# One YOCO step: Mamba-2 layer, shared keys and values, dilated attention

A Trainium2 kernel in Tile, and a series of changes to it. Each change is traced through the code, then its result is given.

The kernel projects 544 token columns (512 prompt, 32 sample) with weights and activations split into high and low float32r parts, then runs a causal convolution and a chunked state-space layer over four head groups. A second half projects keys and values, and eight heads attend over three dilated groups before the output projection. Projection tiles are Python generators: `run(n)` advances a filler by up to `n` steps between the stages of the state-space or attention units, so code order depends on step counts. Large activations share 13 slab slots of tag `s`, short-lived tiles share four slots of tag `t`, and PSUM is divided into three `pj` and five `ss` banks. Tile orders engines and DMAs by semaphores from the reads and writes it has seen in code order.

## The inputs

The reference program's inputs, by name, type and shape:

~~~text
x_prompt: float32 [1, 512, 1024]
x_sample: float32 [8, 4, 1024]
state_ssm: float32 [1, 8, 32, 64, 128]
state_conv: float32 [1, 8, 3, 3072]
cache_kv: float32 [8, 1024, 2, 8, 128]
a_norm: float32 [1, 1024]
a_w_in: float32 [1, 1024, 5152]
a_conv_w: float32 [1, 4, 3072]
a_conv_b: float32 [1, 3072]
a_dt_bias: float32 [1, 32]
a_A_log: float32 [1, 32]
a_D: float32 [1, 32]
a_gate_norm: float32 [1, 2048]
a_w_out: float32 [1, 2048, 1024]
rel_bias: float32 [32, 24]
kv_norm: float32 [1024]
w_kv: float32 [1024, 2048]
b_norm: float32 [1, 1024]
b_w_in: float32 [1, 1024, 4096]
b_w_out: float32 [1, 1024, 1024]
final_norm: float32 [1024]
~~~

## The kernel

This version passes the check below. Parts that the changes do not touch are left out, as marked.

~~~python
import math
from contextlib import ExitStack
import numpy as np
import concourse.bacc as bacc
import concourse.bass as bass
import concourse.tile as tile
from concourse import mybir
from concourse._compat import with_exitstack
from concourse.masks import make_identity
F32 = mybir.dt.float32
F32R = mybir.dt.float32r
AF = mybir.ActivationFunctionType
ALU = mybir.AluOpType
AX = mybir.AxisListType
D = 1024
SEQ = 512
NB = 8
TS = 4
T = SEQ + NB * TS
HA = 256
HB = T - HA
KD = D // 128
NH = 32
HP = 64
NG = 4
NST = 128
INNER = 2048
CONV = 3072
NCT = CONV // 128
ATH = 8
PAST = 1024
NU = 640
SK = NU + TS
V0N = 32 * 63
V1N = 160
VN = V0N + 2 * V1N
EPS = 1e-5
NEG = -1e30
SLAB = 13
Z_AT = {1: range(2, 4), 2: range(4, 6), 3: range(6, 16)}
IN_ORDER = []
for _g in range(4):
    IN_ORDER += [("x", 16 + _g), ("x", 20 + _g)] + [("x", 4 * _g + _i) for _i in range(4)]
    if _g == 0:
        IN_ORDER[3:3] = [("z", 0), ("z", 1)]
    IN_ORDER += [("z", _i) for _i in Z_AT.get(_g, ())]
OCN, SKIP = 2, 1
POOL_A = (0, 1, 2, 3)
POOL_B = (0, 1, 2)
PRO, OFF, PACE = 9, 8, (57, 62, 64, 44)
LA, FA, FB = 2, 14, 15
def _bucket(dist):
    n = np.maximum(dist, 0)
    nf = np.maximum(n, 1).astype(np.float32)
    large = 16 + (np.log(nf / np.float32(16.0)) / np.float32(math.log(2048 / 16)) * np.float32(16.0)).astype(np.int32)
    return np.where(n < 16, n, np.minimum(large, 31))
# ... lines 57 to 64 left out
def _union():
    low = np.arange(512)
    return np.concatenate([low[low % 16 < TS], np.arange(512, PAST)])
def _bias_one_hots():
# ... lines 69 to 81 left out
    for dil, nw in ((1, 128), (4, 128), (16, 128)):
        for t in range(TS):
            dd = PAST + t - pos
            smp.append(_one_hot(dd, (dd >= 0) & (dd % dil == 0) & (dd // dil <= nw)))
    return np.concatenate(parts, 1), np.stack(smp, 1)
def _consts():
# ... lines 88 to 106 left out
def tile_yoco_step(
    ctx: ExitStack,
    tc: tile.TileContext,
    xT, w_in, w_dt, w_out, wkv, wb, wo, gains, convp, dconst, dskip, sconv, s0, ck, cv,
    rel, ohp, ohs, cst, seg,
    yT, kvT, convT, ssmP, ssmS,
):
    nc = tc.nc
    dma = nc.sync.dma_start
    pinned = [False]
    def pin(ins):
        if pinned[0]:
            tc.keep_in_program_order(ins)
    hold = tc.keep_in_program_order
    def mm(*a, **k):
        pin(nc.tensor.matmul(*a, **k))
    def transpose(*a):
        pin(nc.tensor.transpose(*a))
    const = ctx.enter_context(tc.tile_pool(name="const", bufs=1))
    slab = ctx.enter_context(tc.tile_pool(name="slab", bufs=SLAB))
    wpool = ctx.enter_context(tc.tile_pool(name="wpool", bufs=2))
    psum = ctx.enter_context(tc.tile_pool(name="psum", bufs=1, space=bass.MemoryType.PSUM))
    dram = ctx.enter_context(tc.tile_pool(name="dram", bufs=1, space=bass.MemoryType.DRAM))
    def half(name, dt=F32, shape=(128, 4, T)):
        return slab.tile(list(shape), dt, name=name, tag="s")
    def pj(name, cols=512):
        return psum.tile([128, cols], F32, name=name, tag="pj", bufs=3)
    def pss(name, shape=(128, 512)):
        return psum.tile(list(shape), F32, name=name, tag="ss", bufs=5)
    def f32(ap):
        return ap.bitcast(F32)
    x_t = [half("x0"), half("x1")]
    gn = const.tile([128, 56], F32, name="gn")
    dma(gn, gains)
    dma(x_t[0][:, :, 0:HA], xT[:, 0:4, 0:HA])
    g_a, g_gate, g_kv, g_b, g_f = gn[:, 0:8], gn[:, 8:24], gn[:, 24:32], gn[:, 32:40], gn[:, 40:48]
    ident = const.tile([128, 128], F32, name="ident")
    make_identity(nc, ident)
    ones = const.tile([128, 128], F32, name="ones")
    nc.vector.memset(ones, 1.0)
    inv = const.tile([128, 2], F32, name="inv")
    nc.vector.memset(inv[:, 0:1], 1.0 / D)
    nc.vector.memset(inv[:, 1:2], 0.25 / INNER)
    inv_d, inv_i = inv[:, 0:1], inv[:, 1:2]
    epst = const.tile([128, 1], F32, name="epst")
    nc.vector.memset(epst, EPS)
    warm = const.tile([128, 1], F32, name="warm")
    nc.scalar.activation(warm, epst, AF.Sqrt)
    csts = const.tile([128, 166], F32, name="csts")
    nc.gpsimd.dma_start(csts, cst)
    tri, smask, sel, hls = csts[:, 0:128], csts[:, 128:144], csts[:, 144:160], csts[:, 160:166]
    def fetch_w(src):
        raw = wpool.tile([128, 8, 128], F32, name="wraw", bufs=3)
        dma(raw, src)
        return raw
    def split_w(raw, both=None, lo_eng=nc.vector, fixed=False):
        if both is None:
            hi = wpool.tile([128, 8, 128], F32R, name="whi", bufs=2)
            lo = wpool.tile([128, 8, 128], F32R, name="wlo", bufs=2)
# ... lines 166 to 173 left out
    def load_w(src, both=None, lo_eng=nc.vector):
        raw = fetch_w(src)
        with tc.high_priority():
            return split_w(raw, both, lo_eng)
    def hi_lo_rows(out, src, c, rows=128):
        nc.scalar.activation(out, src, AF.Copy, scale=hls[0:rows, c + 1:c + 2])
        nc.vector.scalar_tensor_tensor(out, src, hls[0:rows, c:c + 1], f32(out), op0=ALU.mult, op1=ALU.add)
# ... lines 181 to 195 left out
    def full(*a, **k):
        for _ in proj_steps(*a, **k):
            pass
    BLK = (0, 128, 256, 384, T - 128)
    def ms_add(ms, sq, inv, first, last):
        for b, c0 in enumerate(BLK):
            mm(ms[:, b:b + 1], sq[:, c0:c0 + 128], inv, start=first and b == 0, stop=last, skip_group_check=True)
    def rstd_of(ms):
        sd = const.tile([128, 5], F32, name="sd", bufs=2)
# ... lines 205 to 215 left out
        rs = const.tile([128, T], F32, name="rstd", tag="rstd", bufs=2)
# ... lines 217 to 219 left out
    def rstd_fin(ms, n, b0s, dg, scale=1.0, later=False, keep=lambda ins: ins):
        nb = len(b0s)
        sd = const.tile([128, 5], F32, name="sd", bufs=2)
        keep(nc.scalar.activation(sd[:, 0:nb], ms[:, 0:nb], AF.Sqrt, bias=epst, scale=scale))
        keep(nc.vector.reciprocal(sd[:, 0:nb], sd[:, 0:nb]))
        for b, b0 in enumerate(b0s):
            w = min(128, n - 128 * b)
            keep(nc.vector.tensor_scalar(dg[:, 128 * b:128 * b + w], ident[:, 128 - w:128], sd[:, b:b + 1], None,
                                         op0=ALU.mult))
# ... lines 229 to 233 left out
    h1d = dram.tile([128, KD, T], F32, name="h1d")
    bvd = dram.tile([8, 32, VN], F32, name="bvd")
    bsd = dram.tile([8, 3, TS, SK], F32, name="bsd")
    acd = dram.tile([128, 128], F32, name="acd")
    ecd = dram.tile([128, 128], F32, name="ecd")
    asd = dram.tile([NH, 32], F32, name="asd")
    esd = dram.tile([NH, 32], F32, name="esd")
    eld = dram.tile([12, NH], F32, name="eld")
    vnd = dram.tile([NB, TS, ATH, 128], F32, name="vnd")
    def dap(t, off, ap):
        a = t[:]
        return bass.AP(tensor=a.tensor, offset=a.offset + off, ap=ap)
    actx = ExitStack()
    wk = actx.enter_context(tc.tile_pool(name="wk_a", bufs=2))
    ac = actx.enter_context(tc.tile_pool(name="ac", bufs=1))
    def tt(name, cols=T):
        return wk.tile([128, cols], F32, name=name, tag="t", bufs=4)
    x_h = [half("xh0", F32R), half("xh1", F32R)]
    x_l = [half("xl0", F32R), half("xl1", F32R)]
    w_raw = [fetch_w(w_in[0])]
    dma(x_t[1][:, :, 0:HA], xT[:, 4:8, 0:HA])
    w_raw.append(fetch_w(w_in[1]))
    for i in range(2):
        dma(x_t[i][:, :, HA:T], xT[:, 4 * i:4 * i + 4, HA:T])
    w_raw.append(fetch_w(w_in[2]))
    wd = wk.tile([128, 8, 32], F32, name="wd", bufs=1)
    dma(wd, w_dt)
    dcs = ac.tile([128, 2], F32, name="dcs")
    dma(dcs, dconst)
    tm = half("tm").rearrange("p a b -> p (a b)")
    segm = tm[:, 0:136]
    dma(segm, seg)
    cvp = ac.tile([128, NCT, 5], F32, name="cvp")
    dma(cvp, convp)
    scv = ac.tile([128, NCT, NB, 3], F32, name="scv")
    dma(scv, sconv)
    dsk = ac.tile([128, 16], F32, name="dsk")
    dma(dsk, dskip)
    cvo = ac.tile([128, NCT, 27], F32, name="cvo")
    sqx = [half("sqx0"), half("sqx1")]
    def x_square(i, c0, c1):
        hold(nc.scalar.activation(sqx[i][:, :, c0:c1], x_t[i][:, :, c0:c1], AF.Square))
    def x_sum(i, c0, c1):
        sq = sqx[i][:, :, c0:c1]
        hold(nc.vector.tensor_tensor(sq[:, 0:2], sq[:, 0:2], sq[:, 2:4], op=ALU.add))
        hold(nc.vector.tensor_tensor(sq[:, 0], sq[:, 0], sq[:, 1], op=ALU.add))
    def x_means(ms, i, c0, c1, one=False):
        n = c1 - c0
        b0s = [min(128 * b, n - 128) for b in range((n + 127) // 128)]
        for b, b0 in enumerate(b0s):
            mm(ms[:, b:b + 1], sqx[i][:, 0, c0 + b0:c0 + b0 + 128], inv_d, start=i + b == 0, stop=one or i == 1,
               skip_group_check=True)
        return ms, n, b0s
    def evac(o, p, rs):
        if rs is None:
# ... lines 289 to 291 left out
    def by_row(t, c0):
        return t[:, c0:c0 + NB * TS].rearrange("p (b c) -> p b c", c=TS)
    def conv_in(ti, pa, rs=None):
        cb = tt("cb", 3 + SEQ + NB * 7)
        cs = cb[:, 3 + SEQ:].rearrange("p (b c) -> p b c", c=7)
        nc.gpsimd.memset(cb[:, 0:3], 0.0)
        nc.gpsimd.tensor_copy(cs[:, :, 0:3], scv[:, ti])
        evac(cb[:, 3:3 + HA], pa[:, 0:HA], None if rs is None else rs[:, 0:HA])
        return cb, cs
    def conv_in2(cbs, pb, rs=None):
        cb, cs = cbs
        evac(cb[:, 3 + HA:3 + SEQ], pb[:, 0:SEQ - HA], None if rs is None else rs[:, HA:SEQ])
        evac(cs[:, :, 3:7], by_row(pb, SEQ - HA), None if rs is None else by_row(rs, SEQ))
    first = [16, 20, 0]
    def part(t, k, c0, c1):
        return t[k // 4][:, k % 4, c0:c1]
# ... lines 308 to 321 left out
    def x_low(c0, c1, pool):
        for k in range(KD):
            hold((nc.gpsimd if k in pool else nc.vector).tensor_tensor(
                part(x_l, k, c0, c1), part(x_t, k, c0, c1), f32(part(x_h, k, c0, c1)), op=ALU.subtract))
    def passes(p, w, c0, c1, one=True, two=True, low_last=False):
        hi, lo = w
        o = p[:, 0:c1 - c0]
        second, third = ((lo, x_h), (hi, x_l)) if low_last else ((hi, x_l), (lo, x_h))
        for k in range(KD if one else 0):
            mm(o, hi[:, k, :], part(x_h, k, c0, c1), start=k == 0, stop=False)
            mm(o, second[0][:, k, :], part(second[1], k, c0, c1), start=False, stop=False)
        for k in range(KD if two else 0):
            mm(o, third[0][:, k, :], part(third[1], k, c0, c1), start=False, stop=k == KD - 1)
# ... lines 335 to 340 left out
    rs_x = const.tile([128, T], F32, name="rstd", tag="rstd", bufs=2)
# ... lines 342 to 392 left out
    tok = ac.tile([128, 6, 3, NH], F32, name="tok")
    dec = ac.tile([128, 12, NH], F32, name="dec")
    nega = ac.tile([128, 1], F32, name="nega")
    dp = [None]
    def dt_proj():
        dp[0] = pss("dp")
        for k in range(KD):
            for j in range(4):
                xk = x_t[k // 4][:, k % 4, :]
                o = dp[0][32 * j:32 * j + 32]
                mm(o[:, 0:128], wd[:, k, :], xk[:, 128 * j:128 * j + 128], start=k == 0, stop=False, skip_group_check=True)
                mm(o[:, 128:136], wd[:, k, :], xk[:, SEQ + 8 * j:SEQ + 8 * j + 8], start=False, stop=k == KD - 1,
                   skip_group_check=True)
    def dt_chain():
        nc.vector.tensor_scalar(t0, dp[0][:, 0:136], dcs[:, 0:1], None, op0=ALU.add)
        nc.vector.scalar_tensor_tensor(t1, t0, -1.0, t0, op0=ALU.mult, op1=ALU.min)
        nc.scalar.activation(t2, t1, AF.Exp)
        tc.keep_in_program_order(nc.scalar.activation(nega, dcs[:, 1:2], AF.Exp))
        nc.vector.tensor_scalar(t3, t2, 1.0, None, op0=ALU.add)
        nc.scalar.activation(t1, t3, AF.Ln)
        nc.vector.tensor_scalar(t3, t3, -1.0, 1e-30, op0=ALU.add, op1=ALU.max)
        nc.vector.reciprocal(t3, t3)
        nc.vector.tensor_tensor(t1, t1, t2, op=ALU.mult)
        nc.vector.tensor_tensor(t1, t1, t3, op=ALU.mult)
        nc.vector.tensor_scalar(t3, t2, -0.5, 1.0, op0=ALU.mult, op1=ALU.add)
        nc.vector.tensor_tensor(t3, t3, t2, op=ALU.mult)
        nc.vector.tensor_tensor(t1, t1, t3, op=ALU.max)
        nc.vector.scalar_tensor_tensor(t0, t0, 0.0, t1, op0=ALU.max, op1=ALU.add)
        nc.vector.tensor_scalar(t1, t0, nega, -1.0, op0=ALU.mult, op1=ALU.mult)
        nc.vector.tensor_tensor_scan(t2, segm, t1, 0.0, op0=ALU.mult, op1=ALU.add)
        nc.scalar.activation(t3, t2, AF.Exp)
        for c0, n, w in ((0, 1, 128), (128, 2, TS)):
            v = t2[:, c0:c0 + n * w].rearrange("p (n w) -> p n w", w=w)
            o = t4[:, c0:c0 + n * w].rearrange("p (n w) -> p n w", w=w)
            nc.vector.tensor_tensor(o, v[:, :, w - 1:w].to_broadcast([128, n, w]), v, op=ALU.subtract)
        nc.scalar.activation(t4, t4, AF.Exp)
        nc.vector.tensor_tensor(t4, t4, t0, op=ALU.mult)
        dma(acd, t2[:, 0:128])
        dma(ecd, t3[:, 0:128])
        for j in range(4):
            rows = slice(32 * j, 32 * j + 32)
            dma(asd[:, 8 * j:8 * j + 8], t2[rows, 128:136])
            dma(esd[:, 8 * j:8 * j + 8], t3[rows, 128:136])
            dma(dap(eld, (4 + 2 * j) * NH, [[1, NH], [NH, 2]]), t3[rows, 131:136:4])
        dma(dap(eld, 0, [[1, 128], [1, 1]]), t3[:, 127:128])
        dma(dec, dap(eld, 0, [[0, 128], [1, 12 * NH]]))
        nc.gpsimd.memset(pads, 0.0)
        for i, s in enumerate((t2, t0, t4)):
            for r in range(2):
                thrice(pads[:, i, 64 * r:64 * r + 64].rearrange("p (b c) -> p b c", c=32), s[:, 128:136])
# ... lines 443 to 456 left out
    def conv(ti, pa, pb, out):
        cbs = conv_in(ti, pa)
        conv_in2(cbs, pb)
        conv_out(ti, cbs, out)
    def conv_out(ti, cbs, out):
        cb, cs = cbs
        nc.gpsimd.tensor_copy(cvo[:, ti, 0:3], cb[:, SEQ:SEQ + 3])
        nc.gpsimd.tensor_copy(cvo[:, ti, 3:27].rearrange("p (b c) -> p b c", c=3), cs[:, :, 4:7])
        n = SEQ + NB * 7
        o = tt("co", n)
        nc.scalar.activation(o, cb[:, 0:n], AF.Identity, scale=cvp[:, ti, 0:1], bias=cvp[:, ti, 4:5])
        for k in range(1, 4):
            nc.vector.scalar_tensor_tensor(o, cb[:, k:k + n], cvp[:, ti, k:k + 1], o, op0=ALU.mult, op1=ALU.add)
        th = cb[:, 0:n]
        nc.scalar.activation(th, o, AF.Tanh)
        nc.vector.scalar_tensor_tensor(out[:, 0:SEQ], th[:, 0:SEQ], 1.0, o[:, 0:SEQ], op0=ALU.add, op1=ALU.mult)
        nc.vector.scalar_tensor_tensor(out[:, SEQ:T].rearrange("p (b c) -> p b c", c=TS), samp(th), 1.0, samp(o),
                                       op0=ALU.add, op1=ALU.mult)
# ... lines 475 to 477 left out
    def bc(ap, n):
        return ap[:, :, None].to_broadcast([ap.shape[0], ap.shape[1], n])
    BT, CT = half("BT"), half("CT")
# ... lines 481 to 483 left out
    ssq = ac.tile([128, T], F32, name="ssq")
    def conv_dst(ti):
        if ti >= 16:
            return (BT if ti < 20 else CT)[:, ti % 4, :]
        if ti % 4 == 0:
            xs_t[ti // 4] = half("xs")
        return xs_t[ti // 4][:, ti % 4, :]
    def conv_tile(ti, w):
        pa, pb = pj("pa"), pj("pb")
        yield from proj_steps(pa, [w], x_h, x_l, 0, HA)
        yield from proj_steps(pb, [w], x_h, x_l, HA, T)
        conv(ti, pa[:, 0:HA], pb[:, 0:HB], conv_dst(ti))
    def z_part(g, i, th, p, c0, c1):
        p = p[:, 0:c1 - c0]
        nc.scalar.activation(th[:, c0:c1], p, AF.Tanh, scale=0.5)
        nc.vector.scalar_tensor_tensor(uz_t[g][:, i, c0:c1], th[:, c0:c1], 1.0, p, op0=ALU.add, op1=ALU.mult)
    def z_tile(zi, w):
        g, i = zi // 4, zi % 4
        if i == 0:
            uz_t[g] = half("uz")
        th = tt("zth")
        for c0, c1 in ((0, HA), (HA, T)):
            p = pj("pa" if c0 == 0 else "pb")
            yield from proj_steps(p, [w], x_h, x_l, c0, c1)
            z_part(g, i, th, p, c0, c1)
        z_done[g] = i + 1
        if g in v_done:
# ... lines 511 to 519 left out
    def gate_mul_a(g, i):
        vi, uz = v_t[g][:, i, :], uz_t[g][:, i, :]
        last = g == 3
        (nc.vector if last else nc.gpsimd).tensor_tensor(vi, vi, uz, op=ALU.mult)
        if g == 0 and i == 0:
            nc.scalar.activation(ssq, vi, AF.Square)
            return
        sq = tt("sq")
        nc.scalar.activation(sq, vi, AF.Square)
        nc.gpsimd.tensor_tensor(ssq, ssq, sq, op=ALU.add)
    grp = {}
    def ssm_chunk(g, c):
        if c == 0:
            v_t[g] = half("v")
            grp[g] = {"st": None}
        xs, v, G = xs_t[g], v_t[g], grp[g]
        hs = slice(8 * g, 8 * g + 8)
        cc = slice(c * 128, (c + 1) * 128)
        m_t = wk.tile([128, 8, 128], F32, name="m", bufs=2)
        dma(m_t, dap(acd, (32 * c + 8 * g) * 128, [[0, 128], [128, 8], [1, 128]]))
        for h in range(8):
            nc.scalar.activation(m_t[:, h, :], m_t[:, h, :], AF.Relu, scale=-1.0,
                                 bias=tok[:, c, 0, 8 * g + h:8 * g + h + 1])
        nc.scalar.activation(m_t, m_t, AF.Exp, scale=-1.0)
        cbp = pss("cbp")
        transpose(cbp[:, 128:256], BT[:, g, cc], ident)
        mm(cbp[:, 0:128], BT[:, g, cc], CT[:, g, cc], start=True, stop=True)
        xp = pss("xp", (128, 4, 128))
        for i in range(4):
            transpose(xp[:, i, :], xs[:, i, cc], ident)
        bt = wk.tile([128, 128], F32, name="btok")
        nc.scalar.copy(bt, cbp[:, 128:256])
        xph = xp.rearrange("p a (h d) -> p (a h) d", d=HP)
        xdt = wk.tile([128, 8, HP], F32, name="xdt", tag="xd", bufs=3)
        nc.vector.tensor_tensor(xdt, xph, bc(tok[:, c, 1, hs], HP), op=ALU.mult)
        xdd = wk.tile([128, 8, HP], F32, name="xdd", tag="xd", bufs=3)
        nc.vector.tensor_tensor(xdd, xph, bc(tok[:, c, 2, hs], HP), op=ALU.mult)
        cbm = wk.tile([128, 128], F32, name="cbm")
        nc.vector.tensor_tensor(cbm, cbp[:, 0:128], tri, op=ALU.mult)
        nc.vector.tensor_tensor(m_t, m_t, cbm[:, None, :].to_broadcast([128, 8, 128]), op=ALU.mult)
        ea = None
        if c:
            ea = wk.tile([128, 4, 128], F32, name="ea", bufs=1)
            for s in range(2):
                dma(ea[64 * s:64 * s + 64], dap(ecd, (32 * c + 8 * g + s) * 128, [[0, 64], [256, 4], [1, 128]]))
        yield
        csp = pss("csp", (128, 8, HP))
        mm(csp.rearrange("p a b -> p (a b)"), bt, xdd.rearrange("p a b -> p (a b)"), start=True, stop=True)
        st = G["st"]
        sn = wk.tile([128, 8, HP], F32, name="st")
        if c:
            nc.gpsimd.tensor_tensor(sn, st, bc(dec[:, c, hs], HP), op=ALU.mult)
            nc.vector.tensor_tensor(sn, csp, sn, op=ALU.add)
            yo = pss("yo", (128, 4, 128))
            for i in range(4):
                mm(yo[:, i, :], st[:, 2 * i:2 * i + 2, :].rearrange("p a b -> p (a b)"), CT[:, g, cc],
                   start=True, stop=True)
            nc.vector.tensor_tensor(ea, yo, ea, op=ALU.mult)
        else:
            nc.scalar.copy(sn, csp)
        G["st"] = sn
        yd = pss("yd", (128, 4, 128))
        for i in range(4):
            for s in range(2):
                mm(yd[64 * s:64 * s + 64, i, :], xdt[:, 2 * i + s, :], m_t[:, 2 * i + s, :], start=True, stop=True)
        if c == 0:
            nc.scalar.copy(v[:, :, cc], yd)
        else:
            nc.vector.tensor_tensor(v[:, :, cc], yd, ea, op=ALU.add)
        if c == 3:
            nc.scalar.dma_start(ssmP[:, 512 * g:512 * g + 512], sn.rearrange("p a b -> p (a b)"))
    def ssm_quad(g, q):
        xs, v, G = xs_t[g], v_t[g], grp[g]
        hs = slice(8 * g, 8 * g + 8)
        if q == 0:
            bp = wk.tile([128, 2, 4, 32], F32, name="bp", bufs=1)
            cp = wk.tile([128, 2, 4, 32], F32, name="cp", bufs=1)
# ... lines 597 to 601 left out
            as_ = wk.tile([128, 8, 32], F32, name="as", bufs=1)
            dma(as_, dap(asd, 8 * g * 32, [[0, 128], [32, 8], [1, 32]]))
            es = wk.tile([128, 4, 32], F32, name="es", bufs=1)
# ... lines 605 to 610 left out
        for jp in range(2):
            s_t.append(wk.tile([128, 2, 512], F32, name="s0", bufs=2))
            dma(s_t[jp], s0[g, :, 4 * q + 2 * jp:4 * q + 2 * jp + 2, :])
        xpd = wk.tile([128, 4, 4, 32], F32, name="xpd", bufs=1)
# ... lines 615 to 627 left out
        bt = wk.tile([128, 128], F32R, name="btr", bufs=1)
        hi_lo_rows(bt, cbp[:, 128:256], 0)
        cbm = wk.tile([128, 16], F32, name="cbs")
        with tc.high_priority():
            nc.vector.tensor_tensor(cbm, cbp[:, 0:16], smask, op=ALU.mult)
        yos = wk.tile([128, 512], F32, name="yos", bufs=1)
        nc.scalar.copy(yos, yo)
        xph = xp.rearrange("p a (h d) -> p (a h) d", d=HP)
        xdt = wk.tile([128, 8, HP], F32, name="xdt", tag="xd", bufs=3)
        with tc.high_priority():
            nc.vector.tensor_tensor(xdt, xph, bc(tok[:, 4 + q, 1, hs], HP), op=ALU.mult)
        xdd = wk.tile([128, 8, HP], F32, name="xdd", tag="xd", bufs=3)
        with tc.high_priority():
            nc.vector.tensor_tensor(xdd, xph, bc(tok[:, 4 + q, 2, hs], HP), op=ALU.mult)
        xr = wk.tile([128, 8, HP], F32R, name="xr", bufs=1)
        hi_lo_rows(xr, xdd, 2)
        ms = wk.tile([128, 8, 16], F32, name="ms")
# ... lines 645 to 660 left out
        tmp = wk.tile([128, 4, 4, TS], F32, name="ytmp")
# ... lines 662 to 677 left out
    def v_split(g, i):
        gg = g_gate[:, 4 * g + i:4 * g + i + 1]
        if i == 0:
            v_h[g], v_l[g] = half("vh", F32R), half("vl", F32R)
        nc.scalar.activation(v_h[g][:, i, :], v_t[g][:, i, :], AF.Copy, scale=gg)
        nc.vector.scalar_tensor_tensor(v_l[g][:, i, :], v_t[g][:, i, :], gg, f32(v_h[g][:, i, :]),
                                       op0=ALU.mult, op1=ALU.subtract)
    v_h, v_l = [None] * 4, [None] * 4
    def filler_a():
        nxt = load_w(w_in[5])
        for i, (kind, t) in enumerate(IN_ORDER):
            if i < 5:
                continue
            w = nxt
            if i + 1 < len(IN_ORDER):
                nxt = load_w(w_in[i + 1])
            yield from (conv_tile if kind == "x" else z_tile)(t, w)
            if kind == "x" and t == 3:
                yield from tok_transposes()
            if kind == "z" and t in (13, 14):
                for j in range(4):
                    v_split(t - 13, j)
    def run(n):
        for _ in range(n):
            if next(fill, 0) == 0:
                return
    units = [(f, (g, i)) for g in range(4) for f, i in
             ((ssm_chunk, 0), (ssm_chunk, 1), (ssm_quad, 0), (ssm_chunk, 2), (ssm_chunk, 3), (ssm_quad, 1))]
    conv_in2(cbs[2], pb2, rs_x)
    uz_t[0] = half("uz")
    ths = half("zth")
    th = [ths[:, 0, :], ths[:, 1, :]]
    dt_proj()
    for c0, c1 in ((0, HA), (HA, T)):
        for i in range(2):
            p = pj("pa")
            passes(p, w_more[i], c0, c1, low_last=True)
            with tc.high_priority():
                z_part(0, i, th[i], p, c0, c1)
        if c0 == 0:
            conv_out(first[0], cbs[0], conv_dst(first[0]))
            dt_chain()
            conv_out(first[1], cbs[1], conv_dst(first[1]))
    conv_out(first[2], cbs[2], conv_dst(first[2]))
    z_done[0] = 2
    fill = filler_a()
    run((PRO - 5) * 48 + OFF)
    live = []
    for u in range(len(units) + 1):
        pace = PACE[min(u, len(units) - 1) // 6]
        if u < len(units):
            live.append(units[u][0](*units[u][1]))
            next(live[u])
        run(pace // 2)
        if u:
            next(live[u - 1], 0)
            run(pace - pace // 2)
            next(live[u - 1], 0)
            if u == len(units):
                run(10000)
            if u % 6 == 0:
# ... lines 739 to 743 left out
    for g in (2, 3):
        for i in range(4):
            v_split(g, i)
    ms = pss("ms")
    actx.close()
    bctx = ExitStack()
    wk = bctx.enter_context(tc.tile_pool(name="wk_b", bufs=2))
    h1 = [wk.tile([128, 4, T], F32, name=f"h1_{i}", bufs=1) for i in range(2)]
    def perm(ap, n):
        return ap.rearrange("p (n i r) -> p n r i", n=n, r=4)
    def blk(ap, n):
        return ap.rearrange("p (n r i) -> p n r i", n=n, r=4)
    h_h = [half("hh0", F32R), half("hh1", F32R)]
    h_l = [half("hl0", F32R), half("hl1", F32R)]
    hss = wk.tile([128, T], F32, name="hss", bufs=1)
    def h1_tile(m, pa, pb):
        xk = wk.tile([128, T], F32, name="xk", bufs=2)
        dma(xk, xT[:, m, :])
        hm = h1[m // 4][:, m % 4, :]
        nc.vector.tensor_tensor(blk(hm[:, 0:HA], 2), perm(pa[:, 0:HA], 2), perm(rs_v[:, 0:HA], 2), op=ALU.mult)
        nc.vector.tensor_tensor(blk(hm[:, HA:SEQ], 2), perm(pb[:, 0:SEQ - HA], 2), perm(rs_v[:, HA:SEQ], 2), op=ALU.mult)
        nc.vector.tensor_tensor(hm[:, SEQ:T], pb[:, SEQ - HA:HB], rs_v[:, SEQ:T], op=ALU.mult)
        nc.vector.tensor_tensor(blk(hm[:, 0:SEQ], 4), blk(hm[:, 0:SEQ], 4), perm(xk[:, 0:SEQ], 4), op=ALU.add)
        nc.vector.tensor_tensor(hm[:, SEQ:T], hm[:, SEQ:T], xk[:, SEQ:T], op=ALU.add)
        hh, hl = h_h[m // 4][:, m % 4, :], h_l[m // 4][:, m % 4, :]
        nc.scalar.activation(hh, hm, AF.Copy, scale=g_kv[:, m:m + 1])
        nc.vector.scalar_tensor_tensor(hl, hm, g_kv[:, m:m + 1], f32(hh), op0=ALU.mult, op1=ALU.subtract)
        if m == 0:
            nc.scalar.activation(hss, hm, AF.Square)
            return
        sq = wk.tile([128, T], F32, name="sqb", bufs=2)
        nc.scalar.activation(sq, hm, AF.Square)
        (nc.gpsimd if m < KD - 1 else nc.vector).tensor_tensor(hss, hss, sq, op=ALU.add)
    def load_out(m):
        return [load_w(w_out[m, :, 0:8, :]), load_w(w_out[m, :, 8:16, :])]
    def bias_tables():
        rl = wk.tile([66, 96], F32, name="rl", tag="tv", bufs=1)
        relt = wk.tile([66, 96], F32R, name="relt", bufs=1)
        for i in range(2):
            dma(rl[33 * i:33 * i + 33, :], rel.rearrange("p a b -> p (a b)"))
        hi_lo_rows(relt, rl, 4, 66)
        relt = relt.rearrange("p (a b) -> p a b", a=3)
        def hot(t_, src):
            for i in range(2):
                nc.gpsimd.dma_start(t_[33 * i:33 * i + 33], src)
        def fetch(q):
            oh = wk.tile([66, 2 * SK], F32R, name="oh", tag="tb", bufs=2)
            if q < 2:
                oh = oh[:, 0:VN // 2]
                hot(oh, ohp[:, q * (VN // 2):(q + 1) * (VN // 2)])
            elif q < 8:
                oh = oh.rearrange("p (a b) -> p a b", a=2)
                hot(oh, ohs[:, 2 * q - 4:2 * q - 2, :])
            return oh
        nxt = fetch(0)
        yield
        for q in range(8):
            oh, nxt = nxt, fetch(q + 1)
            if q < 2:
                ov = wk.tile([32, VN // 2], F32, name="ov", tag="tv", bufs=1)
                c = 0
                while c < VN // 2:
                    a = q * (VN // 2) + c
                    g, end = (0, V0N) if a < V0N else (1, V0N + V1N) if a < V0N + V1N else (2, VN)
                    n = min(504, end - a, VN // 2 - c)
                    bp_ = pss("bvp")
                    mm(bp_[0:32, 0:n], relt[:, g, :], oh[:, c:c + n], start=True, stop=True)
                    nc.vector.tensor_copy(ov[:, c:c + n], bp_[0:32, 0:n])
                    c += n
                    yield
                dma(bvd[:, :, q * (VN // 2):(q + 1) * (VN // 2)], ov[0:8, None, :].to_broadcast([8, 32, VN // 2]))
                continue
            bsr = wk.tile([32, 2, SK], F32, name="bsr", tag="tv", bufs=1)
            g, t = divmod(2 * q - 4, TS)
            for i in range(2):
                b0, b1 = pss("bs0"), pss("bs1")
                mm(b0[0:32, 0:512], relt[:, g, :], oh[:, i, 0:512], start=True, stop=True)
                mm(b1[0:32, 0:SK - 512], relt[:, g, :], oh[:, i, 512:SK], start=True, stop=True)
                nc.vector.tensor_copy(bsr[:, i, 0:512], b0[0:32])
                nc.scalar.copy(bsr[:, i, 512:SK], b1[0:32, 0:SK - 512])
                yield
            dma(bsd[:, g, t:t + 2, :], bsr[0:8])
# ... lines 826 to 828 left out
    for m in range(KD):
        w = nxt
        pa, pb = pj("pa"), pj("pb")
        if m == 0:
            full(pa, w, v_h, v_l, 0, HA, 0, 12)
            full(pb, w, v_h, v_l, HA, T, 0, 12)
            full(pa, w, v_h, v_l, 0, HA, 12, 15)
            full(pb, w, v_h, v_l, HA, T, 12, 15)
            ms_add(ms, ssq, inv_i, True, True)
            full(pa, w, v_h, v_l, 0, HA, 15)
            full(pb, w, v_h, v_l, HA, T, 15)
            nxt = load_out(1)
            prev = pa, pb
            continue
        if m == 1:
            full(pa, w, v_h, v_l, 0, HA, 0, 5)
            rs_v = rstd_of(ms)
            h1_tile(0, *prev)
            full(pa, w, v_h, v_l, 0, HA, 5)
        else:
            full(pa, w, v_h, v_l, 0, HA)
        if m + 1 < KD:
            nxt = load_out(m + 1)
        full(pb, w, v_h, v_l, HA, T)
        h1_tile(m, pa, pb)
        next(tables, 0)
    KT = [half("kt0"), half("kt1")]
    Vb = [half("vb0", shape=(128, 4, 4, 128)), half("vb1", shape=(128, 4, 4, 128))]
    Vr = [half("vr0", shape=(128, 4, 4, 128)), half("vr1", shape=(128, 4, 4, 128))]
    vsn = wk.tile([32, ATH, 128], F32, name="vsn", bufs=1)
    def v_out(h, pa, pb):
        vt = wk.tile([128, T], F32, name="vt", bufs=3)
# ... lines 861 to 874 left out
    def regroup():
        for i, r, n in moves[0:3]:
            nc.gpsimd.dma_start(Vr[i][32 * n:32 * n + 32, r], Vb[i][32 * r:32 * r + 32, n])
        del moves[0:3]
    def k_out(h, pa, pb):
# ... lines 880 to 883 left out
        yield
    order = [(v_out, h, 8 + h) for h in range(ATH)] + [(k_out, h, h) for h in range(ATH)]
    nxt = load_w(wkv[8])
    prev = iter(())
    for i, (f, h, wi) in enumerate(order):
        w = [nxt]
        pa, pb = pj("pa"), pj("pb")
        if i == 0:
            full(pa, w, h_h, h_l, 0, HA, 0, 7)
            nxt = load_w(wkv[order[1][2]])
            full(pb, w, h_h, h_l, HA, T, 0, 7)
            full(pa, w, h_h, h_l, 0, HA, 7)
            ms = pss("ms")
            ms_add(ms, hss, inv_d, True, True)
            full(pb, w, h_h, h_l, HA, T, 7)
            prev = pa, pb
            continue
        if i == 1:
            full(pa, w, h_h, h_l, 0, HA, 0, 5)
            rs_h = rstd_of(ms)
            prev = v_out(0, *prev)
            next(prev)
            full(pa, w, h_h, h_l, 0, HA, 5)
        else:
            full(pa, w, h_h, h_l, 0, HA, 0, 5)
            next(prev, 0)
            full(pa, w, h_h, h_l, 0, HA, 5)
        if i + 1 < len(order):
            nxt = load_w(wkv[order[i + 1][2]])
        full(pb, w, h_h, h_l, HA, T, 0, 4)
# ... lines 914 to 924 left out
        if i == 8:
            dma(vnd[:].rearrange("b t h d -> (b t) h d"), vsn)
    b_h, b_l = [half("bh0", F32R)], [half("bl0", F32R)]
    b_h.append(half("bh1", F32R))
    b_l.append(half("bl1", F32R))
    for k in range(KD):
        tmp = wk.tile([128, T], F32, name="hb", bufs=4)
# ... lines 932 to 940 left out
    wk = bctx.enter_context(tc.tile_pool(name="wk_d", bufs=2))
    y_t = [half("y0"), half("y1")]
    o_s = half("os", shape=(128, 2, ATH, 128))
    lse = wk.tile([128, 16], F32, name="lse", bufs=1)
    lsm = wk.tile([128, 16], F32, name="lsm", bufs=1)
    u_s = wk.tile([128, ATH, NB * TS], F32, name="us", bufs=1)
    y_s = wk.tile([128, ATH, NB * TS], F32, name="ys", bufs=1)
    qpad = [wk.tile([128, NB, 32], F32, name=f"qpad{i}", bufs=1) for i in range(2)]
    sbt = wk.tile([128, SK], F32, name="sbt", bufs=1)
# ... lines 950 to 954 left out
    def q_proj(h, g, w):
        if g == 0:
            qp_t[h] = wk.tile([128, 3, SEQ], F32, name="qp", bufs=2)
# ... lines 958 to 965 left out
    def gate_proj(h, w):
        u = y_t[1][:, 3, 0:SEQ] if h == 7 else wk.tile([128, SEQ], F32, name="u", bufs=1)
# ... lines 968 to 998 left out
    def bias_tile(h):
        bt = wk.tile([128, 512], F32, name="bt", bufs=2)
# ... lines 1001 to 1006 left out
    def attend(h, n):
# ... lines 1008 to 1022 left out
        s_ = wk.tile([128, 512], F32, name="s", bufs=3)
        mx = wk.tile([128, 4], F32, name="mx", bufs=4)
# ... lines 1025 to 1040 left out
        pt = wk.tile([128, 3, 128], F32, name="pt", bufs=2)
# ... lines 1042 to 1051 left out
        on = wk.tile([128, 128], F32, name="on", bufs=1)
# ... lines 1053 to 1071 left out
    def sample(h, q):
# ... lines 1073 to 1076 left out
        vn = wk.tile([TS, 4, 128], F32, name="vn", bufs=1)
        dma(vn, dap(vnd, h * 128 + 4 * q * TS * ATH * 128, [[ATH * 128, TS], [TS * ATH * 128, 4], [1, 128]]))
        s1, s2 = pss("s1"), pss("s2")
        for jp in range(2):
            kc = wk.tile([128, 2, NU], F32, name="kc", bufs=2)
# ... lines 1082 to 1089 left out
        ss = wk.tile([128, SK], F32, name="ss", bufs=1)
        mx = wk.tile([128, 4], F32, name="mxs", bufs=2)
# ... lines 1092 to 1101 left out
        for jp in range(2):
            vc.append(wk.tile([128, 2, 5, 128], F32, name="vc", bufs=2))
# ... lines 1104 to 1109 left out
        wt = wk.tile([128, 6, 128], F32, name="wt", bufs=1)
# ... lines 1111 to 1115 left out
        for i in range(6):
            for j in range(4):
                rows = slice(32 * j, 32 * j + 32)
                if i < 5:
                    mm(so[rows, :], wt[:, i, rows], vc[j // 2][:, j % 2, i, :], start=i == 0, stop=False, skip_group_check=True)
                else:
                    mm(so[rows, :], wt[0:TS, 5, rows], vn[:, j, :], start=False, stop=True, skip_group_check=True)
        nc.scalar.activation(o_s[:, q, h, :], so, AF.Copy, scale=mx[:, 3:4])
    def combine():
# ... lines 1125 to 1135 left out
        def all_groups(a):
            return a[:, None, :, :].to_broadcast([16, 3, 4, TS])
# ... lines 1138 to 1152 left out
        nc.vector.tensor_tensor(cm, sel[:, None, :].to_broadcast([128, 16, 16]), bc(ws, 16), op=ALU.mult)
        yield
        oc = pss("oc", (128, ATH, 2, 16))
        for h in range(ATH):
            for q in range(2):
                mm(oc[:, h, q, :], o_s[:, q, h, :], cm[:, 2 * h + q, :], start=True, stop=True)
                if q:
                    run(OCN)
        nc.scalar.copy(y_s, oc.rearrange("p h q c -> p h (q c)"))
        sample_y()
    def sample_y():
        if len(late_smp) == 1:
            nc.vector.scalar_tensor_tensor(y_s, y_s, 0.5, u_s, op0=ALU.mult, op1=ALU.mult)
            for i in range(2):
                split2(y_h[i][:, :, SEQ:T], y_l[i][:, :, SEQ:T], y_s[:, 4 * i:4 * i + 4, :])
        late_smp.append(1)
    op_t, op_n, bt_t, late_att, late_smp = {}, {}, {}, [], []
    tiles = []
    for h in range(1, ATH):
        tiles += [(q_proj, (h, g), 3 * h + g) for g in range(3)]
        if h in (2, 4):
            tiles.append((gate_proj, (h // 2 - 1,), 23 + h // 2))
    tiles += [(gate_proj, (h,), 24 + h) for h in (2, 3, 4, 7, 5, 6)]
    def filler():
        nxt = load_w(wb[tiles[0][2]])
        for i, (f, a, _) in enumerate(tiles):
            w = nxt
            if i + 1 < len(tiles):
                nxt = load_w(wb[tiles[i + 1][2]])
            yield from f(*a, w)
        yield from out_proj()
    def out_proj():
        h2 = [half("h2"), half("h2")]
        for i in range(2):
            dma(h2[i], h1d[:, 4 * i:4 * i + 4, :])
        e = half("e").rearrange("p a b -> p (a b)")
        accs, tmps = [e[:, HB * i:HB * i + HB] for i in range(2)], [e[:, HB * (2 + i):HB * (3 + i)] for i in range(2)]
        dgs = [e[:, HB * (4 + i):HB * (5 + i)] for i in range(2)]
        wos = {}
        def get(m):
            if m < KD and m not in wos:
                wos[m] = load_w(wo[m], None if m < 2 else half("wo", F32R, (128, 2, 8, 128)), nc.gpsimd)
        def norm_sum(part, c0, c1):
            n = c1 - c0
            b0s = (0, 128, n - 128) if n > 256 else (0, 128)
            ms = pss("ms")
            for s_ in (0, 1):
                for b, b0 in enumerate(b0s):
                    mm(ms[:, b:b + 1], (accs, tmps)[s_][part if s_ == 0 else 1][:, b0:b0 + 128], inv_d,
                       start=s_ == 0 and b == 0, stop=s_ == 1, skip_group_check=True)
            return ms, n, b0s
        def norm_mul(sums, part, c0, c1):
            ms, n, b0s = sums
            rs = rstd_fin(ms, n, b0s, dgs[part])
            for m in range(0, KD, 2):
                hm = h2[m // 4][:, m % 4:m % 4 + 2, c0:c1]
                nc.vector.tensor_tensor(hm, hm, rs[:, None, 0:n].to_broadcast([128, 2, n]), op=ALU.mult)
                dma(yT[:, m:m + 2, c0:c1], hm)
        get(0)
        parts = ((HA, T), (0, HA))
        for part, (c0, c1) in enumerate(parts):
            n = c1 - c0
            acc = accs[part]
            for m in range(KD):
                get(m + 1)
                p = pj("pa")
                yield from proj_steps(p, [wos[m]], y_h, y_l, c0, c1)
                if part and m == 0:
                    sums = norm_sum(0, *parts[0])
                if part and m == 1:
                    norm_mul(sums, 0, *parts[0])
                hm = h2[m // 4][:, m % 4, c0:c1]
                sq = acc if m == 0 else tmps[m % 2]
                nc.vector.tensor_tensor(hm, p[:, 0:n], hm, op=ALU.add)
                nc.scalar.activation(sq[:, 0:n], hm, AF.Square)
                if 0 < m < KD - 1:
                    nc.gpsimd.tensor_tensor(acc[:, 0:n], acc[:, 0:n], sq[:, 0:n], op=ALU.add)
                nc.scalar.activation(hm, hm, AF.Copy, scale=g_f[:, m:m + 1])
        norm_mul(norm_sum(1, *parts[1]), 1, *parts[1])
    ahead = [0]
    def run(n):
        m = min(n, ahead[0]) if n > OCN else 0
        ahead[0] -= m
        for _ in range(n - m):
            if next(fill, 0) == 0:
                return
    units = [(f, (h, i)) for h in range(ATH - 1) for f, i in
             ((attend, 0), (sample, 0), (attend, 1), (attend, 2), (sample, 1), (attend, 3))]
    units += [(attend, (7, 2)), (sample, (7, 0)), (sample, (7, 1)), (attend, (7, 3)), (combine, ()), (attend, (7, 0)), (attend, (7, 1))]
    for g in range(3):
        for _ in q_proj(0, g, load_w(wb[g])):
            pass
    fill = filler()
    live = []
    for u in range(len(units) + LA + 1):
        i = u - LA
        if u == len(units) - 3 + SKIP:
            ahead[0] = ATH * OCN
        if i >= 1:
            next(live[i - 1], 0)
        if 0 <= i < len(units):
            next(live[i], 0)
            run(FA)
            next(live[i], 0)
        if u < len(units):
            f, a = units[u]
            if f is attend and a[0] not in bt_t:
                bt_t[a[0]] = bias_tile(a[0])
            live.append(f(*a))
            next(live[u])
        run(FB)
    run(10000)
    bctx.close()
_IN = ("xT", "w_in", "w_dt", "w_out", "wkv", "wb", "wo", "gains", "convp", "dconst", "dskip", "sconv", "s0", "ck", "cv",
       "rel", "ohp", "ohs", "cst", "seg")
_OUT = {
    "yT": (128, KD, T),
    "kvT": (128, 16, T),
    "convT": (128, NCT, 27),
# ... lines 1272 to 1274 left out
def _pack(i):
    i = {k: np.asarray(v) for k, v in i.items()}
    def wtiles(w, k):
        n = w.shape[1] // 128
        return w.reshape(k, 128, n, 128).transpose(2, 1, 0, 3)
    def cols(v):
        return v.reshape(-1, 128).T
    x = np.concatenate([i["x_prompt"].reshape(SEQ, D), i["x_sample"].reshape(NB * TS, D)], 0)
    wa = i["a_w_in"][0]
    order = [t + 16 if k == "x" else t for k, t in IN_ORDER]
    wb = wtiles(i["b_w_in"][0], KD)
    border = [8 * g + h for h in range(ATH) for g in range(3)] + list(range(24, 32))
    cache = i["cache_kv"][:, _union()]
    ck = cache[:, :, 0].reshape(2, 4, NU, ATH, 128).transpose(3, 0, 4, 1, 2)
    cv = cache[:, :, 1].reshape(2, 4, 5, 128, ATH, 128).transpose(4, 0, 3, 1, 2, 5)
    rel = np.concatenate([i["rel_bias"], np.full((1, 24), NEG, np.float32)], 0).reshape(33, 3, 8)
    rel = np.concatenate([rel, np.zeros((33, 3, 24), np.float32)], 2)
    ohp, ohs = _bias_one_hots()
    cst, seg = _consts()
    out = {
# ... lines 1295 to 1304 left out
        "dconst": np.tile(np.stack([i["a_dt_bias"][0], i["a_A_log"][0]], 1), (4, 1)),
# ... lines 1306 to 1338 left out
def kernel(**inputs):
# ... lines 1340 to 1342 left out
    ins = [nc.dram_tensor(k, arrays[k].shape, mybir.dt.from_np(arrays[k].dtype), kind="ExternalInput").ap() for k in _IN]
    outs = [nc.dram_tensor(k, s, F32, kind="ExternalOutput").ap() for k, s in _OUT.items()]
# ... lines 1345 to 1349 left out
~~~

## The check

Each version is built for the chip and then run in the instruction-level simulator with its race detector on. The run must end, and the outputs must be finite and agree with the reference within bounds. A version can fail by a data race (a PSUM bank conflict among them), a semaphore race, a deadlock, NaN or inf, wrong values, a read of memory that it has not written, or a refusal by the build. The simulator fills memory that was never written with NaN and refuses most reads of bytes that still belong to an earlier tile. Tile gives a tile its slot at its first write; tiles of one tag take their slots in the order in which the code first writes them, while other ready work may be reordered; a deadlock over slots is found when the kernel is built.

## Change 1, to the kernel above

~~~diff
--- before.py
+++ after.py
@@ -756,6 +756,7 @@
     h_h = [half("hh0", F32R), half("hh1", F32R)]
     h_l = [half("hl0", F32R), half("hl1", F32R)]
     hss = wk.tile([128, T], F32, name="hss", bufs=1)
+    sqs = [None]
     def h1_tile(m, pa, pb):
         xk = wk.tile([128, T], F32, name="xk", bufs=2)
         dma(xk, xT[:, m, :])
@@ -773,7 +774,9 @@
             return
         sq = wk.tile([128, T], F32, name="sqb", bufs=2)
         nc.scalar.activation(sq, hm, AF.Square)
-        (nc.gpsimd if m < KD - 1 else nc.vector).tensor_tensor(hss, hss, sq, op=ALU.add)
+        if m < KD - 1:
+            nc.gpsimd.tensor_tensor(hss, hss, sq, op=ALU.add)
+        sqs[0] = sq
     def load_out(m):
         return [load_w(w_out[m, :, 0:8, :]), load_w(w_out[m, :, 8:16, :])]
     def bias_tables():
~~~

The change stops `h1_tile` from adding the square of the last tile, `m == KD - 1`, into `hss` on the vector engine, and stores each `sq` in a new list `sqs`. Two things are to be checked: whether all eight squares reach the sum `ms` that `rstd_of` reads for `rs_h`, and whether each `sqb` tile keeps its slot until its last reader has run.

For `m == 0` the scalar engine writes `hss` with `AF.Square` and `h1_tile` returns. For `m` from 1 to 6 `nc.gpsimd.tensor_tensor(hss, hss, sq, op=ALU.add)` adds six more squares. For `m == 7` the test `if m < KD - 1:` is false, so `sq` goes only into `sqs[0]`, and no printed line reads that list. The sum is still `ms_add(ms, hss, inv_d, True, True)`, which reads `hss` alone with weight 1/1024. Seven of eight squares reach `ms`.

Tag `sqb` has two slots for seven tiles. The first six are freed by their add on GpSimd, and the seventh has no reader after its `AF.Square`, so no slot is taken early.

`rs_h = rstd_of(ms)` therefore sees about 7/8 of the mean and comes out larger by about sqrt(8/7), or 1.069. `h_h` and `h_l` carry only the `g_kv` scale, so the key and value projections depend on `rs_h` for their norm. Keys and values are about 7 percent too large, and the attention built on them is wrong.

Verdict: it gives wrong values.

Result: the version gave wrong values.

~~~text
output 0 (1, 512, 1024): relative error 9.345e-02 (under 2e-2 is asked for); farthest at (0, 385, 248): 1.726670742034912 for -1.5885306596755981
output 1 (8, 4, 1024): relative error 1.576e-01 (under 2e-2 is asked for); farthest at (2, 2, 542): -2.2190589904785156 for 1.2338542938232422
output 2 (1, 1, 32, 64, 128): relative error 8.974e-06 (under 2e-2 is asked for); farthest at (0, 0, 24, 33, 71): 6.916701793670654 for 6.916773796081543
output 3 (1, 8, 32, 64, 128): relative error 2.127e-06 (under 2e-2 is asked for); farthest at (0, 3, 29, 63, 45): 1.320410132408142 for 1.3204412460327148
output 4 (1, 1, 3, 3072): relative error 3.530e-06 (under 2e-2 is asked for); farthest at (0, 0, 0, 361): -3.6879563331604004 for -3.687979221343994
[cut]
~~~

## Change 2, to the kernel above

This one passes the check and is taken as given; later changes start from it.

~~~diff
--- before.py
+++ after.py
@@ -44,7 +44,7 @@
     if _g == 0:
         IN_ORDER[3:3] = [("z", 0), ("z", 1)]
     IN_ORDER += [("z", _i) for _i in Z_AT.get(_g, ())]
-OCN, SKIP = 2, 1
+OCN = 1
 POOL_A = (0, 1, 2, 3)
 POOL_B = (0, 1, 2)
 PRO, OFF, PACE = 9, 8, (57, 62, 64, 44)
@@ -526,7 +526,11 @@
             return
         sq = tt("sq")
         nc.scalar.activation(sq, vi, AF.Square)
-        nc.gpsimd.tensor_tensor(ssq, ssq, sq, op=ALU.add)
+        if last and i == 3:
+            sq_last.append(sq)
+        else:
+            nc.gpsimd.tensor_tensor(ssq, ssq, sq, op=ALU.add)
+    sq_last = []
     grp = {}
     def ssm_chunk(g, c):
         if c == 0:
@@ -756,6 +760,7 @@
     h_h = [half("hh0", F32R), half("hh1", F32R)]
     h_l = [half("hl0", F32R), half("hl1", F32R)]
     hss = wk.tile([128, T], F32, name="hss", bufs=1)
+    sqs = [None]
     def h1_tile(m, pa, pb):
         xk = wk.tile([128, T], F32, name="xk", bufs=2)
         dma(xk, xT[:, m, :])
@@ -773,7 +778,9 @@
             return
         sq = wk.tile([128, T], F32, name="sqb", bufs=2)
         nc.scalar.activation(sq, hm, AF.Square)
-        (nc.gpsimd if m < KD - 1 else nc.vector).tensor_tensor(hss, hss, sq, op=ALU.add)
+        if m < KD - 1:
+            nc.gpsimd.tensor_tensor(hss, hss, sq, op=ALU.add)
+        sqs[0] = sq
     def load_out(m):
         return [load_w(w_out[m, :, 0:8, :]), load_w(w_out[m, :, 8:16, :])]
     def bias_tables():
@@ -834,7 +841,8 @@
             full(pb, w, v_h, v_l, HA, T, 0, 12)
             full(pa, w, v_h, v_l, 0, HA, 12, 15)
             full(pb, w, v_h, v_l, HA, T, 12, 15)
-            ms_add(ms, ssq, inv_i, True, True)
+            ms_add(ms, ssq, inv_i, True, False)
+            ms_add(ms, sq_last[0], inv_i, False, True)
             full(pa, w, v_h, v_l, 0, HA, 15)
             full(pb, w, v_h, v_l, HA, T, 15)
             nxt = load_out(1)
@@ -894,7 +902,8 @@
             full(pb, w, h_h, h_l, HA, T, 0, 7)
             full(pa, w, h_h, h_l, 0, HA, 7)
             ms = pss("ms")
-            ms_add(ms, hss, inv_d, True, True)
+            ms_add(ms, hss, inv_d, True, False)
+            ms_add(ms, sqs[0], inv_d, False, True)
             full(pb, w, h_h, h_l, HA, T, 7)
             prev = pa, pb
             continue
@@ -1156,7 +1165,7 @@
         for h in range(ATH):
             for q in range(2):
                 mm(oc[:, h, q, :], o_s[:, q, h, :], cm[:, 2 * h + q, :], start=True, stop=True)
-                if q:
+                if OCN and q % 2:
                     run(OCN)
         nc.scalar.copy(y_s, oc.rearrange("p h q c -> p h (q c)"))
         sample_y()
@@ -1229,11 +1238,8 @@
                     nc.gpsimd.tensor_tensor(acc[:, 0:n], acc[:, 0:n], sq[:, 0:n], op=ALU.add)
                 nc.scalar.activation(hm, hm, AF.Copy, scale=g_f[:, m:m + 1])
         norm_mul(norm_sum(1, *parts[1]), 1, *parts[1])
-    ahead = [0]
     def run(n):
-        m = min(n, ahead[0]) if n > OCN else 0
-        ahead[0] -= m
-        for _ in range(n - m):
+        for _ in range(n):
             if next(fill, 0) == 0:
                 return
     units = [(f, (h, i)) for h in range(ATH - 1) for f, i in
@@ -1246,8 +1252,6 @@
     live = []
     for u in range(len(units) + LA + 1):
         i = u - LA
-        if u == len(units) - 3 + SKIP:
-            ahead[0] = ATH * OCN
         if i >= 1:
             next(live[i - 1], 0)
         if 0 <= i < len(units):
~~~

## Change 3, on top of change 2

~~~diff
--- before.py
+++ after.py
@@ -708,21 +708,18 @@
     units = [(f, (g, i)) for g in range(4) for f, i in
              ((ssm_chunk, 0), (ssm_chunk, 1), (ssm_quad, 0), (ssm_chunk, 2), (ssm_chunk, 3), (ssm_quad, 1))]
     conv_in2(cbs[2], pb2, rs_x)
+    for i in range(2):
+        conv_out(first[i], cbs[i], conv_dst(first[i]))
+    dt_proj()
+    dt_chain()
+    conv_out(first[2], cbs[2], conv_dst(first[2]))
     uz_t[0] = half("uz")
-    ths = half("zth")
-    th = [ths[:, 0, :], ths[:, 1, :]]
-    dt_proj()
+    th = [tt("zth"), tt("zth")]
     for c0, c1 in ((0, HA), (HA, T)):
         for i in range(2):
             p = pj("pa")
             passes(p, w_more[i], c0, c1, low_last=True)
-            with tc.high_priority():
-                z_part(0, i, th[i], p, c0, c1)
-        if c0 == 0:
-            conv_out(first[0], cbs[0], conv_dst(first[0]))
-            dt_chain()
-            conv_out(first[1], cbs[1], conv_dst(first[1]))
-    conv_out(first[2], cbs[2], conv_dst(first[2]))
+            z_part(0, i, th[i], p, c0, c1)
     z_done[0] = 2
     fill = filler_a()
     run((PRO - 5) * 48 + OFF)
~~~

The change moves the three `conv_out` calls and `dt_chain` ahead of the first z tiles, puts `dt_proj` behind two of them, takes `zth` from `tt` instead of the slab, and drops the raised priority. Two things are to be checked: whether the `cb`, `co` and `zth` tiles can share the four slots of tag `t` without a circular wait, and whether the reordered first writes of tag `s` find free slots.

`conv_in` takes each `cb` from `tt`, whose `tag="t"` has `bufs=4`. The three `cb` tiles hold three slots and the first `co` takes the fourth. A `conv_out` call is the last user of its own `cb` and `co`, and reads no other tile of the tag, so it returns two slots before the next `co` is written. All three calls now stand ahead of the z loop, and none reads a `zth`. Both `zth` tiles find slots freed by earlier lines, so no circle can close.

In tag `s` the printed tiles ahead are `x0`, `x1`, `xh0`, `xh1`, `xl0`, `xl1`, `tm`, `sqx0` and `sqx1`, nine in all. The new first writes are `BT`, `CT`, `xs` and `uz`, in that order. The slots of `sqx0` and `sqx1` come free after their last reads in `x_means`, ahead of these writes, so the four new tiles find slots, and `zth` no longer uses the slab.

`dt_proj` still precedes `dt_chain`, which reads `dp[0]`. Dropping `tc.high_priority()` changes only the choice among ready work: `z_part` still waits for the matmuls into `p`.

Verdict: it passes the check.

Result: the version passed the check.

## Change 4, on top of change 2

~~~diff
--- before.py
+++ after.py
@@ -47,7 +47,7 @@
 OCN = 1
 POOL_A = (0, 1, 2, 3)
 POOL_B = (0, 1, 2)
-PRO, OFF, PACE = 9, 8, (57, 62, 64, 44)
+PRO, OFF, PACE = 7, 14, (72, 62, 64, 44)
 LA, FA, FB = 2, 14, 15
 def _bucket(dist):
     n = np.maximum(dist, 0)
@@ -708,10 +708,13 @@
     units = [(f, (g, i)) for g in range(4) for f, i in
              ((ssm_chunk, 0), (ssm_chunk, 1), (ssm_quad, 0), (ssm_chunk, 2), (ssm_chunk, 3), (ssm_quad, 1))]
     conv_in2(cbs[2], pb2, rs_x)
+    for i in range(2):
+        conv_out(first[i], cbs[i], conv_dst(first[i]))
+    dt_proj()
+    dt_chain()
+    conv_out(first[2], cbs[2], conv_dst(first[2]))
     uz_t[0] = half("uz")
-    ths = half("zth")
-    th = [ths[:, 0, :], ths[:, 1, :]]
-    dt_proj()
+    th = [tt("zth"), tt("zth")]
     for c0, c1 in ((0, HA), (HA, T)):
         for i in range(2):
             p = pj("pa")
~~~

The change adds `conv_out` and `dt_chain` calls around `dt_proj` ahead of the z loop, which keeps its own `conv_out` and `dt_chain` calls, moves `zth` to `tt`, and alters `PRO`, `OFF` and `PACE`. Two things are to be checked: whether every `conv_out` call finds the convolution input in its `cb`, and whether `xs_t[0]` and `tok` are written before `ssm_chunk(0, 0)` reads them.

`conv_out` sets `th = cb[:, 0:n]` and writes the `AF.Tanh` result there, over the convolution input. The added lines call it for all three `first` tiles, and the z loop and the line after it call it again with the same `cbs`. The second call convolves tanh values and copies them into `cvo`. This place fails, but as wrong numbers, which only a comparison of outputs can show.

`run((PRO - 5) * 48 + OFF)` now gives 2 * 48 + 14 = 110 steps, at 48 to a tile. `filler_a` starts with x tiles 1, 2 and 3, which need 144, so it stands 14 steps into tile 3. `tok_transposes` is entered only after that tile, under `if kind == "x" and t == 3:`.

The unit loop then calls `next(live[u])` for `ssm_chunk(0, 0)` ahead of any `run(pace // 2)`, so the 72 in `PACE` comes too late. The activation with `bias=tok[:, c, 0, 8 * g + h:8 * g + h + 1]` reads `tok` with no write ahead of it. That read stands before the `xs` transposes, whose part 3 is unwritten as well, and before any output is compared.

Verdict: it reads memory that it has not written, or goes out of bounds.

Result: the version read memory that it had not written, or went out of bounds.

~~~text
RuntimeError: Attempt to read data for sbuf tensor tok_449 (id: 50) accessed memory that's uninitialized
~~~
